# A change to a kernel

A Trainium2 kernel in Tile. Each change is traced through the code before it is run; then its result is given, and at the end why.

## The inputs

From the reference program:

~~~python
D_MODEL = 2048
BATCH = 1
SEQ = 512
DEPTH = 1
GLA_HEADS = 4
GLA_DK = 128
GLA_DV = 256
GLA_RANK = 16
GLA_TAU = 16.0
GLA_CHUNK = 64
DIFF_HEADS = 4
DIFF_DQK = 128
DIFF_DV = 2 * DIFF_DQK
Q_BLOCK = 128
D_FF = 5632
CONV_W = 3
EPS = 1e-6
GLA_QK = GLA_HEADS * GLA_DK
GLA_V = GLA_HEADS * GLA_DV
DIFF_QK = DIFF_HEADS * 2 * DIFF_DQK
DIFF_V = DIFF_HEADS * DIFF_DV
MIX_WIDTH = GLA_V + DIFF_V
IN_SPLITS = (GLA_QK, GLA_QK, GLA_V, GLA_V, GLA_RANK, DIFF_QK, DIFF_QK, DIFF_V)
IN_COLS = sum(IN_SPLITS)
kernel_name = 'hybrid_gla_diffattn_convffn'
_drawn_inputs = setup_inputs
def setup_inputs(seed: int = 0) -> dict:
    key = jax.random.key(seed)
    ks = jax.random.split(key, 20)
    nrm = lambda k, shape: jax.random.normal(k, shape, jnp.float32)
    gain = lambda k, n: 1.0 + 0.1 * nrm(k, (DEPTH, n))
    return {
        'x': nrm(ks[0], (BATCH, SEQ, D_MODEL)),
        'attn_pre_norm': gain(ks[1], D_MODEL),
        'w_in': nrm(ks[2], (DEPTH, D_MODEL, IN_COLS)) * D_MODEL ** -0.5,
        'w_alpha_up': nrm(ks[3], (DEPTH, GLA_RANK, GLA_QK)) * GLA_RANK ** -0.5,
        'b_alpha': 0.1 * nrm(ks[4], (DEPTH, GLA_QK)),
        'gla_norm': gain(ks[5], GLA_DV),
        'lambda_q1': 0.1 * nrm(ks[6], (DEPTH, DIFF_DQK)),
        'lambda_k1': 0.1 * nrm(ks[7], (DEPTH, DIFF_DQK)),
        'lambda_q2': 0.1 * nrm(ks[8], (DEPTH, DIFF_DQK)),
        'lambda_k2': 0.1 * nrm(ks[9], (DEPTH, DIFF_DQK)),
        'diff_norm': gain(ks[10], DIFF_DV),
        'w_o': nrm(ks[11], (DEPTH, MIX_WIDTH, D_MODEL)) * MIX_WIDTH ** -0.5,
        'attn_post_norm': gain(ks[12], D_MODEL),
        'ffn_pre_norm': gain(ks[13], D_MODEL),
        'w_ffn_in': nrm(ks[14], (DEPTH, D_MODEL, 2 * D_FF)) * D_MODEL ** -0.5,
        'conv_w': nrm(ks[15], (DEPTH, CONV_W, D_FF)) * CONV_W ** -0.5,
        'conv_b': 0.02 * nrm(ks[16], (DEPTH, D_FF)),
        'w_ffn_out': nrm(ks[17], (DEPTH, D_FF, D_MODEL)) * D_FF ** -0.5,
        'ffn_post_norm': gain(ks[18], D_MODEL),
    }
def setup_inputs(seed=0):
    import zlib
    import numpy as np
    out = dict(_drawn_inputs(seed))
    spreads = {}
    factors = {'conv_b': 4.942}
    for name, (base, spread) in spreads.items():
        noise = np.random.default_rng([zlib.crc32(name.encode()), seed]).standard_normal(out[name].shape)
        drawn = base * np.exp(spread * noise) if base else spread * noise
        out[name] = __import__('jax').numpy.asarray(drawn.astype(out[name].dtype))
    for name, factor in factors.items():
        out[name] = (out[name] * factor).astype(out[name].dtype)
    return out
~~~

## The kernel

This version passes the check below. Parts that the changes do not touch are left out, as marked.

~~~python
import math
from contextlib import ExitStack
import concourse.bass as bass
import concourse.tile as tile
from concourse import mybir
from concourse.masks import make_identity
from concourse._compat import with_exitstack
F32 = mybir.dt.float32
F32R = mybir.dt.float32r
U8 = mybir.dt.uint8
AF = mybir.ActivationFunctionType
ALU = mybir.AluOpType
AX = mybir.AxisListType
PSUM = bass.MemoryType.PSUM
P = 128
D = 2048
S = 512
NT = S // P
KT = D // P
EPS = 1e-6
GH, GDK, GDV, RANK = 4, 128, 256, 16
TAU = 16.0
DH, DQK, DDV = 4, 128, 256
DFF = 5632
# ... lines 25 to 27 left out
GR = 1024
# ... lines 29 to 32 left out
def hybrid_layer(ctx: ExitStack, tc: tile.TileContext, x, attn_pre_norm, w_in, w_alpha_up, b_alpha,
# ... lines 34 to 39 left out
    w_o3 = w_o[0].rearrange("(k p) c -> p k c", p=P)
    w_f3 = w_ffn_in[0].rearrange("(k p) c -> p k c", p=P)
    w_y3 = w_ffn_out[0].rearrange("(k p) c -> p k c", p=P)
    def dma(o, i):
        return nc.sync.dma_start(out=o, in_=i)
# ... lines 45 to 49 left out
    tt = nc.vector.tensor_tensor
    ts = nc.vector.tensor_scalar
    stt = nc.vector.scalar_tensor_tensor
    mm = nc.tensor.matmul
    small = ctx.enter_context(tc.tile_pool(name="small", bufs=8))
    const = ctx.enter_context(tc.tile_pool(name="const", bufs=1))
    psm = ctx.enter_context(tc.tile_pool(name="psm", bufs=4, space=PSUM))
    psa = ctx.enter_context(tc.tile_pool(name="psa", bufs=4, space=PSUM))
    wpool = ctx.enter_context(tc.tile_pool(name="w", bufs=6))
# ... lines 59 to 64 left out
    ah = const.tile([P, NT, KT, P], F32R, name="ah")
    al = const.tile([P, NT, KT, P], F32R, name="al")
    def bank(pool=None):
        return (pool or psa).tile([P, 512], F32, name="bank", tag="bank")
    SHIFT = {0: 0, 64: 16, -64: 112}
    small_pools = []
    side = [64]
    def narrow_place():
        side[0] = -side[0]
        return side[0]
    fill = []
    pace = [0.0, 0.0]
# ... lines 77 to 86 left out
    def drain():
        while fill:
            for _ in fill.pop(0):
                pass
    def load(src, a):
        raw = wpool.tile([P, GR], F32, name="raw", tag="raw", bufs=4)
        dma(raw.rearrange("p (a b) -> p a b", a=a), src)
        return raw
    def granule(src, a, raw=None, spare=None, place=0):
        if raw is None:
            raw = load(src, a)
        if spare in small_pools:
            hi, lo = (spare.tile([P, GR], F32R, name=v, tag="split") for v in ("whi", "wlo"))
        else:
            o = SHIFT[place]
            hi, lo = ((spare or wpool).tile([P, GR + 128], F32R, name=v, tag="split")[:, o:o + GR]
                      for v in ("whi", "wlo"))
        act(hi, raw, AF.Copy)
        tt(lo, raw, hi.bitcast(F32), ALU.subtract)
        r = "p (a b) -> p a b"
        return hi.rearrange(r, a=a), lo.rearrange(r, a=a)
# ... lines 108 to 110 left out
        r = small.tile([P, width], F32, name="rs", tag="rs")
        nc.gpsimd.tensor_tensor(r, t, nhalf[:, :width], ALU.pow)
        return r
    def split(hi, lo, src):
        act(hi, src, AF.Copy)
        tt(lo, src, hi.bitcast(F32), ALU.subtract)
# ... lines 117 to 124 left out
    def bcast_row(tile_ap, row):
        dma(tile_ap, row.partition_broadcast(P))
    def mm_t(banks, g, w, t0, t1, first=0, last=KT // 4 - 1, some=range(4)):
        for i in some:
            n = i // 2
            for k in (2 * (i % 2), 2 * (i % 2) + 1):
                kk = 4 * g + k
                wh = w[0][:, k, n * P:(n + 1) * P]
                wl = w[1][:, k, n * P:(n + 1) * P]
# ... lines 134 to 138 left out
    def proj_t(w3, col, emit, order=tuple(range(KT // 4))):
        banks = [bank(psm) for _ in range(2)]
# ... lines 141 to 147 left out
    def mm_n(banks, t, g, w, first=None, last=None):
# ... lines 149 to 155 left out
    def proj_n(w3, col, emit, order=tuple(range(KT)), first=0, banks=None, seq=tuple(range(KT // 2)), upto=KT // 2):
        if banks is None:
            banks = [bank(psm) for _ in range(NT)]
        for i in range(first, upto):
            g = seq[i]
            w = granule(w3[:, order[2 * g]:order[2 * g] + 2, col:col + 512], 2)
            for t in range(NT):
                mm_n(banks, t, g, w, i == 0, i == KT // 2 - 1)
                if i == KT // 2 - 1:
                    emit(t, banks[t])
            step()
        return banks
# ... lines 168 to 170 left out
    def load_t(src, a):
        raw = room["rt"].tile([P, GR], F32, name="rt", tag="rt", bufs=room.get("bufs", 4))
        dma(raw.rearrange("p (a b) -> p a b", a=a), src)
        return raw
    class Unit:
        def __init__(self, a, block, prods, chain, out, narrow=True):
# ... lines 177 to 179 left out
        def run(self, seg, op, raws):
            c = seg[0]
            if seg[1] == "0":
                self.banks[c] = self.chain(c)
            for g in range(2):
                turn[0] += 1
                hl = granule(None, self.a, raws[g], spare=sp3 if sp3 and turn[0] % 4 == 0 else None,
                             place=narrow_place() if self.narrow else 0)
                self.prods(self.banks[c], op, g, hl, seg[1] == "0")
                step()
        def more(self, raws, j):
            for g in range(2):
                nc.gpsimd.dma_start(out=raws[g].rearrange("p (a b) -> p a b", a=self.a),
                                    in_=self.block(0, j, g), accum_op=ALU.add)
        def ahead(self):
            self.e = [room["rt"].tile([P, GR], F32, name="rt", tag="rt", bufs=4) for _ in range(2)]
            self.begin()
            for g in range(2):
                dma(self.e[g].rearrange("p (a b) -> p a b", a=self.a), self.block(1, 1, g))
            self.more(self.e, 1)
        def begin(self):
            self.t = [load_t(self.block(0, 0, g), self.a) for g in range(2)]
        def x0(self):
            if self.t is None:
                self.begin()
            self.run("x0", "a11", self.t)
            self.more(self.t, 1)
# ... lines 207 to 212 left out
        def z0(self):
            if not self.x_done:
                self.out("x0", self.banks["x"])
            self.run("z0", "s5", self.t)
            self.out("z0", self.banks["z"])
        def fetch(self):
            self.b22 = [load(self.block(1, 1, g), self.a) for g in range(2)]
        def y0(self):
            if self.b22 is None:
                self.fetch()
            for g in range(2):
                tt(self.t[g], self.t[g], self.b22[g], ALU.add)
            self.run("y0", "s2", self.t)
            self.out("y0", self.banks["y"])
        def z1(self):
            self.run("z1", "s3", self.b22)
            if not self.x_done:
                self.e = self.b22
                self.more(self.e, 1)
            self.out("z1", self.banks["z"])
        def fetch21(self):
            self.b21 = [load(self.block(1, 0, g), self.a) for g in range(2)]
        def x1(self):
            if self.b21 is None:
                self.fetch21()
            self.run("x1", "a12", self.b21)
            self.out("x1", self.banks["x"])
        def y1(self):
            self.run("y1", "s7", self.e)
            self.out("y1", self.banks["y"])
            for g in range(2):
                tt(self.t[g], self.t[g], self.b21[g], ALU.add)
        def y2(self):
            self.run("y2", "a22", self.t)
            self.out("y2", self.banks["y"])
    NOW = dict(skip_group_check=True)
    HK = KT // 2
    part = {"a11": (0, 0), "a12": (0, 1), "s7": (1, 0), "a22": (1, 1)}
    up = {}
    for n, (i, j) in part.items():
        up[n] = tuple(v[:, 2 * i:2 * i + 2, HK * j:HK * (j + 1), :] for v in (ah, al))
    def up_room(pool):
        for n in ("s5", "s2", "s3"):
            up[n] = tuple(pool.tile([P, 2, HK, P], F32R, name=f"{n}{v}", bufs=1) for v in "hl")
    def up_prods(b, op, g, w, start):
        sh, sl = up[op]
        for n in range(2):
            o = b[:, 256 * n:256 * (n + 1)].rearrange("p (t c) -> p t c", c=P)
            for k in range(4):
                wh = w[0][:, k, n * P:(n + 1) * P]
                wl = w[1][:, k, n * P:(n + 1) * P]
                kk = 4 * g + k
                mm(o, wh, sh[:, :, kk, :], start=start and kk == 0 and n == 0, stop=False, **NOW)
                mm(o, wh, sl[:, :, kk, :], start=False, stop=False, **NOW)
                mm(o, wl, sh[:, :, kk, :], start=False, stop=kk == HK - 1, **NOW)
    def token_prods(b, op, g, w, start):
        sh, sl = up[op]
        for n in range(2):
            o = b[:, 256 * n:256 * (n + 1)]
            for k in range(4):
                kk = 4 * g + k
                wh, wl = (v[:, k, :] for v in w)
                mm(o, sh[:, n, kk, :], wh, start=start and kk == 0 and n == 0, stop=False, **NOW)
                mm(o, sh[:, n, kk, :], wl, start=False, stop=False, **NOW)
                mm(o, sl[:, n, kk, :], wh, start=False, stop=kk == HK - 1, **NOW)
    def seven(ch):
        return bank(psa if ch == "y" else psm)
    def quarters(quad, copy, done):
        p1 = []
        def out(seg, v):
            if seg == "x0":
                p1.append(copy())
                act(p1[0], v, AF.Copy)
            elif seg == "z0":
                tt(quad(1, 1), v, p1[0], ALU.subtract)
            elif seg == "y0":
                stt(quad(0, 1), v, -1.0, p1[0], ALU.mult, ALU.subtract)
            elif seg == "z1":
                tt(quad(0, 1), quad(0, 1), v, ALU.add)
            elif seg == "x1":
                act(quad(0, 0), v, AF.Copy)
            elif seg == "y1":
                tt(quad(1, 1), quad(1, 1), v, ALU.subtract)
                done(1)
            elif seg == "y2":
                tt(quad(1, 0), v, p1[0], ALU.add)
                done(0)
        return lambda seg, b: out(seg, b.rearrange("p (n t) -> p n t", n=2))
    dram = ctx.enter_context(tc.tile_pool(name="dram", bufs=1, space=bass.MemoryType.DRAM))
    gqd, gkd, bd, dqd, dkd = ([dram.tile([P, 2, S], F32, name=f"{n}{i}") for i in range(m)]
                              for n, m in (("gqd", 2), ("gkd", 2), ("bd", 2), ("dqd", 4), ("dkd", 4)))
    gvd, dvd = ([dram.tile([P, NT, 256], F32, name=f"{n}{h}") for h in range(4)] for n in ("gvd", "dvd"))
# ... lines 305 to 310 stand in the diff
    start = ExitStack()
    sa = start.enter_context(tc.tile_pool(name="sa", bufs=2, side="right"))
    small_pools.append(sa)
    def big8(name):
        return sa.tile([P, 2048], F32, name=name, tag="big8", bufs=5)
    def first_half(c):
        gb = big8("gb")
        jb = sa.tile([P, GR], F32, name="jb", bufs=1)
        xts = [big8("xt") for _ in range(NT)]
        H2 = [slice(1024 * i, 1024 * (i + 1)) for i in range(2)]
        H4 = [slice(512 * i, 512 * (i + 1)) for i in range(4)]
        rs, raws, w = {}, {}, {}
        banks = [bank(psm) for _ in range(NT)]
        col = C_GV + 512 * c
        def load_x(t):
            for i in range(2):
                dma(xts[t][:, H2[i]], x2[t * P:(t + 1) * P, H2[i]])
        def load_w(*gs):
            for g in gs:
                raws[g] = load(w_in3[:, 2 * g:2 * g + 2, col:col + 512], 2)
        def weights(g):
            w[g] = granule(None, 2, raws[g], spare=sa if g == 3 else None)
        def square(t):
            ss = small.tile([P, 2], F32, name="ss2", tag="ss2", bufs=4)
# ... lines 335 to 337 left out
            nc.gpsimd.tensor_tensor(sm, ss[:, 0:1], ss[:, 1:2], ALU.add)
            rs[t] = rsqrt_mean(sm, D)
        def scale(t, *ps):
            for i in ps:
                stt(xts[t][:, H4[i]], xts[t][:, H4[i]], rs[t], gb[:, H4[i]], ALU.mult, ALU.mult)
# ... lines 343 to 345 left out
        def prods(t, *gs):
            for g in gs:
                mm_n(banks, t, g, w[g])
        load_x(0)
        bcast_row(gb[:, H2[0]], attn_pre_norm[0, H2[0]])
# ... lines 351 to 355 left out
        bcast_row(gb[:, H2[1]], attn_pre_norm[0, H2[1]])
        square(0)
        scale(0, 0, 1)
        weights(0)
        turn(0, 0, 1)
        weights(1)
        weights(2)
        square(1)
        prods(0, 0, 1)
        scale(1, 0, 1)
        prods(0, 2)
        weights(3)
        turn(1, 0, 1)
        square(2)
        prods(0, 3)
# ... lines 371 to 393 left out
        banks = first_half(0)
    sa.tile([P, 120], F32, name="pad", bufs=1)
# ... lines 396 to 398 left out
    so = early.enter_context(tc.tile_pool(name="so", bufs=1, side="right", reuse_waits="tile"))
    room["rt"] = rq = sums.enter_context(tc.tile_pool(name="rq", bufs=4, reuse_waits="tile"))
    mb = sums.enter_context(tc.tile_pool(name="mb", bufs=2, reuse_waits="tile"))
    mp = sums.enter_context(tc.tile_pool(name="mp", bufs=2, reuse_waits="tile"))
    up_room(so)
    so.tile([P, 120], F32, name="pad", bufs=1)
# ... lines 405 to 501 left out
    def s7_sums():
        for i in range(2):
            r = pair_tile("s7r").rearrange("p n (k c) -> p (n k) c", c=P)
            s7raw.append(r)
            parts = [[v[:, 2 * n + i, :HK, :].bitcast(F32) for v in (ah, al)] for n in range(2)]
# ... lines 507 to 511 left out
    def mixer_sums():
# ... lines 513 to 516 left out
        def put(n, i):
            split(up[n][0][:, i], up[n][1][:, i], q[i])
        def add(t, r, c, i, op):
            for v in (ah, al):
                tt(t, t, part_of(v, r, c, i), op)
# ... lines 522 to 537 left out
    def mix_unit(cols2, dsts, prods, store=dma):
        st = {}
        T = [slice(0, 256), slice(256, 512)]
        by_token = prods is token_prods
        def block(i, j, g):
            return w_in3[:, HK * i + 4 * g:HK * i + 4 * g + 4, cols2[j]:cols2[j] + 256]
# ... lines 544 to 553 left out
        def done(j):
# ... lines 555 to 564 left out
    pace[0] = 2.5
    proj_n(w_in3, C_GV, gv_out, first=4, banks=banks)
    drain()
# ... lines 568 to 570 left out
    pace[0], pace[1] = 0.5, 0.0
# ... lines 572 to 582 left out
    for i, u in enumerate(units):
# ... lines 584 to 589 left out
        if nxt is None:
            early.close()
            ga = mixer.enter_context(tc.tile_pool(name="ga", bufs=2, side="right", reuse_waits="tile"))
            u.fetch21()
            gla_in[0] = gla_load(0)
        if i == 0:
            drain()
# ... lines 597 to 614 left out
    drain()
    sums.close()
    mc = mixer.enter_context(tc.tile_pool(name="mc", bufs=2, reuse_waits="tile"))
    now, agenda = [0], {}
    def spawn(gen, at):
        agenda.setdefault(max(math.ceil(at), now[0]), []).append(gen)
    def tick():
        for gen in agenda.pop(now[0], []):
            wait = next(gen, None)
            if wait is not None:
                agenda.setdefault(now[0] + wait, []).append(gen)
        now[0] += 1
    def tg(name):
        return mc.tile([P, S], F32, name=name, tag="tg", bufs=4)
# ... lines 629 to 658 left out
        stt(qe.rearrange(V, n=nb), dv[:, :, hs:], SG, q.rearrange(V, n=nb)[:, :, hs:], ALU.mult, ALU.mult)
# ... lines 660 to 668 left out
    def gla_tail(h):
# ... lines 670 to 693 left out
        st, last = None, None
        for c in range(5):
# ... lines 696 to 721 left out
            last = go, rsqrt_mean(ss, GDV)
            yield STATE_EVERY - 1
    def query_block(h, qb):
# ... lines 725 to 765 left out
        tt(r2, ls[1], lam, ALU.mult)
        p, p1 = ps[0][0], ps[1][0]
        ts(p1[:, :nk], p1[:, :nk], r2, None, ALU.mult)
        stt(p[:, :nk], p[:, :nk], ls[0], p1[:, :nk], ALU.mult, ALU.subtract)
        yield 2
        tb = bank()
# ... lines 772 to 775 left out
        act(aT[:, :nk], tb[:, :nk], AF.Copy)
        yield 2
        po = bank()
        for j in range(qb + 1):
            mm(po[:, :DDV], aT[:, j * P:(j + 1) * P], vs[h][:, j, :], start=j == 0, stop=j == qb)
        yield 1
        on = mc.tile([P, DDV], F32, name="on", tag="on", bufs=2)
        tt(on, po[:, :DDV], dnb, ALU.mult)
# ... lines 784 to 787 left out
        act(on, on, AF.Copy, scale=r)
        yield 2
        ob = bank()
# ... lines 791 to 793 left out
        o = mc.tile([P, 2, P], F32, name="do", tag="do", bufs=2)
        act(o, ob[:, :2 * P].rearrange("p (j c) -> p j c", j=2), AF.Copy)
        dma(dod[h][:, :, qb * P:(qb + 1) * P], o)
        if qb == NT - 1:
            heads_done[1] = h + 1
    def gated_row(c, t):
        sg = ga.tile([P, S], F32, name="sg", tag="sg", bufs=3)
        dma(sg, sgd[c][:, t, :])
        o = mc.tile([P, S], F32, name="ro", tag="ro", bufs=2)
        dma(o, god[c][:, t, :])
        yield 3
        tt(o, o, sg, ALU.mult)
        yield 2
        b = bank()
        for j in range(4):
            nc.tensor.transpose(b[:, j * P:(j + 1) * P], o[:, j * P:(j + 1) * P], ident)
        bv = b.rearrange("p (k c) -> p k c", k=4)
        k = slice(8 + 4 * c, 12 + 4 * c)
        yield 1
        act(ah[:, t, k, :], bv, AF.Copy)
        yield 1
        tt(al[:, t, k, :], bv, ah[:, t, k, :].bitcast(F32), ALU.subtract)
    def reload(h):
        assert heads_done[1] > h
        rows = [row("dr", dod[h][:, n, :]).rearrange("p (t c) -> p t c", c=P) for n in range(2)]
        yield 3
        for n in range(2):
            act(ah[:, :, 2 * h + n, :], rows[n], AF.Copy)
# ... lines 822 to 827 stand in the diff
        dma(t, o)
        yield 1
    def gate(c, t, b):
        sg = mc.tile([P, S], F32, name="sg", tag="ro", bufs=2) if (c, t) == (0, 3) else (
            ga.tile([P, S], F32, name="sg", tag="gr", bufs=6) if c else ga.tile([P, S], F32, name="sg", tag="sg", bufs=3))
        act(sg, b, AF.Sigmoid)
        yield 1
        tt(sg, sg, b, ALU.mult)
        dma(sgd[c][:, t, :], sg)
    heads_done = [0, 0]
    gran = []
    def plan_t(col, dst, order):
        banks = []
        def run(i, q, w):
            if not banks:
                banks.extend(bank(psm) for _ in range(2))
            mm_t(banks, order[i], w, 0, NT, order[0], order[-1], (q,))
            if i == 3 and q % 2:
                spawn(held_rows(dst[:, q // 2, :], banks[q // 2]), now[0] + 1)
        for i, g in enumerate(order):
            gran.append((w_in3[:, 4 * g:4 * g + 4, col:col + 256], 4, lambda q, w, i=i: run(i, q, w)))
    def plan_n(w3, col, seq, order=tuple(range(KT)), done=None):
        banks = []
        def run(i, q, w):
            if not banks:
                banks.extend(bank(psm) for _ in range(NT))
            mm_n(banks, q, seq[i], w, i == 0, i == KT // 2 - 1)
            if i == KT // 2 - 1:
                spawn(done(q, banks[q]), now[0] + (2 if q == 0 else 1))
        for i, g in enumerate(seq):
            gran.append((w3[:, order[2 * g]:order[2 * g] + 2, col:col + 512], 2, lambda q, w, i=i: run(i, q, w)))
        return banks
    LATE = (4, 5, 6, 7, 0, 1, 2, 3)
    FIRST = (0, 1, 4, 5, 2, 6, 7, 3)
    order = [(s + 8) % 16 for s in range(KT)]
    for h in range(STRASSEN_HEADS, DH):
        plan_t(C_DQ + 256 * h, dqd[h], (2, 3, 0, 1) if h == STRASSEN_HEADS else (0, 1, 2, 3))
        plan_t(C_DK + 256 * h, dkd[h], (0, 1, 2, 3))
# ... lines 866 to 873 stand in the diff
    spawn(rows_of(1), 8)
    for h in range(GH):
        t0 = 1 + 8 * h * GLA_EVERY
        spawn(gla_head(h), t0)
        for li in range(len(LEVELS)):
            spawn(gla_level(h, li), t0 + (li + 1) * GLA_EVERY)
        spawn(gla_tail(h), t0 + 7 * GLA_EVERY + 1)
    for i in range(DH * NT):
        spawn(query_block(i // NT, i % NT), 3 + i * BLOCK_EVERY)
# ... lines 883 to 888 stand in the diff
    def high(i):
        src, a, _ = gran[i]
        raw = load(src, a)
        hi, lo = (wpool.tile([P, GR + 128], F32R, name=n, tag="split")[:, :GR] for n in ("whi", "wlo"))
        act(hi, raw, AF.Copy)
        splits[i] = [x.rearrange("p (a b) -> p a b", a=a) for x in (hi, lo)] + [hi, lo, raw]
    def low(i):
        _, _, hi, lo, raw = splits[i]
        tt(lo, raw, hi.bitcast(F32), ALU.subtract)
# ... lines 898 to 906 stand in the diff
        while agenda:
            tick()
        spawn(reload(DH - 1), now[0])
        while agenda:
            tick()
    mixer.close()
    x1d = [dram.tile([P, D], F32, name=f"x1d{t}") for t in range(NT)]
    wo, rw, ws = ExitStack(), ExitStack(), ExitStack()
    wp = wo.enter_context(tc.tile_pool(name="wo", bufs=1, reuse_waits="tile"))
    m = wp.tile([P, 4, NT * S], F32, name="m")
    ssm = wp.tile([P, NT, 32], F32, name="ssm")[:, :, :5]
    g1 = {}
    def gain_row(c):
        g1[c] = wp.tile([P, S], F32, name="g1", tag="g1", bufs=2)
        bcast_row(g1[c], attn_post_norm[0, 512 * c:512 * (c + 1)])
    gain_row(0)
    gain_row(1)
    rwp = rw.enter_context(tc.tile_pool(name="rw", bufs=2, side="right", reuse_waits="tile"))
    room.update(rt=rwp, bufs=2)
    def m_row(t):
        return m[:, :, S * t:S * (t + 1)]
    def by_column(v):
        return v.rearrange("p (c x) -> p c x", c=4)
    def evac_m(c, t, b):
# ... lines 931 to 966 stand in the diff
            return w_o3[:, k0:k0 + 4, 512 * c + 256 * j:512 * c + 256 * (j + 1)]
        mt = m[:, c, :].rearrange("p (t e) -> p t e", t=NT)
        p1 = rwp.tile([P, 2, 256], F32, name="p1", bufs=1)
        jk = rwp.tile([P, 2, 256], F32, name="jk7", bufs=1)
        rwp.tile([P, 120], F32, name="pad", bufs=1)
        def quad(h, j):
            return mt[:, 2 * h:2 * h + 2, 256 * j:256 * (j + 1)]
        def gain(h, j, v):
            g = g1[c][:, None, 256 * j:256 * (j + 1)].to_broadcast([P, 2, 256])
            for n in range(2):
                act(jk[:, n, :], v[:, n, :], AF.Square, accum_out=ssm[:, 2 * h + n, c + j:c + j + 1])
            tt(quad(h, j), v, g, ALU.mult)
        def out(seg, b):
# ... lines 980 to 985 stand in the diff
                stt(quad(0, 1), v, -1.0, p1, ALU.mult, ALU.subtract)
# ... lines 987 to 1044 stand in the diff
            nc.vector.reduce_sum(ss, ssm[:, t, :], axis=AX.X)
            rs[t] = rsqrt_mean(ss, D)
        def residual(t):
            stt(m_row(t), m_row(t), rs[t], by_column(xr[t]), ALU.mult, ALU.add)
            dma(by_column(x1d[t]), m_row(t))
        def square(t):
            ss = small.tile([P, 1], F32, name="ss", tag="ss")
            act(by_column(xr[t]), m_row(t), AF.Square, accum_out=ss)
            rs[t] = rsqrt_mean(ss, D)
# ... lines 1054 to 1070 stand in the diff
        scale(0)
        prods(1, 1, 2, 3, 4, 5, 6, 7)
        evac(1)
        turn(0, 0, 1)
        residual(1)
        turn(0, 2, 3)
        square(1)
        scale(1)
        prods(2, 1, 2, 3, 4, 5, 6, 7)
        evac(2)
        turn(1, 0, 1)
        residual(2)
        turn(1, 2, 3)
        square(2)
        prods(3, 1, 2, 3, 4, 5, 6, 7)
        weights_f(wa, 0, 0)
        weights_f(wa, 0, 1)
        scale(2)
        evac(3)
        weights_f(wa, 0, 2)
# ... lines 1091 to 1108 stand in the diff
            mm_t(ba, g, wa[g], 2, 4)
        bb2 = [bank() for _ in range(2)]
        for g in range(3):
            mm_t(bb2, g, wb[g], 2, 4)
        weights_f(wb, DFF, 3)
        mm_t(bb, 3, wb[3], 0, 2)
# ... lines 1115 to 1120 stand in the diff
    rp = ctx.enter_context(tc.tile_pool(name="rp", bufs=4, reuse_waits="tile"))
    fp = ctx.enter_context(tc.tile_pool(name="fa", bufs=2, reuse_waits="tile"))
    sums = ExitStack()
    so = sums.enter_context(tc.tile_pool(name="so", bufs=1, reuse_waits="tile"))
    ud0 = dram.tile([P, 4, S], F32, name="ud0")
    SN = ("a11", "a12", "a22", "s5", "s2", "s7", "s3")
    sd = [{n: dram.tile([P, 2, S], F32, name=f"sd{c}{n}") for n in SN} for c in range(NG // 2)]
    def pair_tile():
        return fp.tile([P, 2, S], F32, name="u", tag="u", bufs=6)
    def flat_tile():
        return pair_tile().rearrange("p n t -> p (n t)")
    def conv(c, b, f):
        act(c, b, AF.Identity, bias=conv_col(3, f), scale=conv_col(2, f))
        stt(c[:, 1:], b[:, :S - 1], conv_col(1, f), c[:, 1:], ALU.mult, ALU.add)
        stt(c[:, 2:], b[:, :S - 2], conv_col(0, f), c[:, 2:], ALU.mult, ALU.add)
        act(c, c, AF.Gelu_apprx_tanh)
    def first_pair(pr):
        c = pair_tile()
        def emit_a(n, b):
            conv(c[:, n, :], b, 2 * pr + n)
        def emit_b(n, b, b2=None):
            s = c[:, n, :]
            if b2 is None:
                tt(s, s, b, ALU.mult)
            else:
                tt(s[:, :2 * P], s[:, :2 * P], b[:, :2 * P], ALU.mult)
                tt(s[:, 2 * P:], s[:, 2 * P:], b2[:, 2 * P:], ALU.mult)
# ... lines 1148 to 1152 left out
        else:
            proj_t(w_f3, 256 * pr, emit_a)
            proj_t(w_f3, DFF + 256 * pr, emit_b)
        dma(ud0[:, 2 * pr:2 * pr + 2, :], c)
    room.update(rt=rp, bufs=4)
# ... lines 1158 to 1160 left out
    def up_sums():
        for i in range(2):
            def blk(r, c):
                return [v[:, 2 * r + i, HK * c:HK * (c + 1), :].bitcast(F32) for v in (ah, al)]
            a11, a12, a21, a22 = blk(0, 0), blk(0, 1), blk(1, 0), blk(1, 1)
# ... lines 1166 to 1168 left out
            tt(q, a21[0], a22[0], ALU.subtract)
            tt(q, q, a21[1], ALU.add)
            tt(q, q, a22[1], ALU.subtract)
            split(up["s5"][0][:, i], up["s5"][1][:, i], q)
            yield
            tt(q, q, a11[0], ALU.subtract)
            tt(q, q, a11[1], ALU.subtract)
            split(up["s2"][0][:, i], up["s2"][1][:, i], q)
            yield
            tt(q, q, a12[0], ALU.add)
            tt(q, q, a12[1], ALU.add)
            split(up["s3"][0][:, i], up["s3"][1][:, i], q)
# ... lines 1181 to 1189 left out
    pace[0] = 1.0
    first_pair(1)
    drain()
    def up_unit(gi, br):
        col0 = DFF * br + 512 * gi
        T = [slice(0, 256), slice(256, 512)]
        st = {}
        def block(i, j, g):
            return w_f3[:, HK * i + 4 * g:HK * i + 4 * g + 4, col0 + 256 * j:col0 + 256 * (j + 1)]
# ... lines 1199 to 1204 left out
        def done(j):
# ... lines 1206 to 1219 left out
    def token_sums(gi, u0, u1):
        c, i = (gi - 1) // 2, (gi - 1) % 2
        T = [slice(0, 256), slice(256, 512)]
        a11, a21, a12, a22 = u0[:, :, T[0]], u0[:, :, T[1]], u1[:, :, T[0]], u1[:, :, T[1]]
        def put(n, src):
            dma(sd[c][n][:, i, :].rearrange("p (n t) -> p n t", n=2), src)
        def add(n, x, y, op):
            t = fp.tile([P, 2, 256], F32, name=n, tag="p1" if gi == NG - 1 and n in ("s7", "s3") else "sum", bufs=2)
            tt(t, x, y, op)
            put(n, t)
            return t
# ... lines 1231 to 1233 left out
        s5 = add("s5", a21, a22, ALU.subtract)
        s2 = add("s2", s5, a11, ALU.subtract)
# ... lines 1236 to 1241 left out
    def stage(c, n):
        raw = staged[c, n] = ff.tile([P, GR], F32, name="st", tag="st", bufs=4)
# ... lines 1244 to 1248 left out
    def down_prods(b, op, g, w, start):
        sh, sl = (piece(v, *place[op]) for v in (ah, al))
# ... lines 1251 to 1262 left out
    def down_unit(c, cb):
        def block(i, j, g):
            gi = 2 * c + 1 + g
            col = 1024 * cb + 512 * j
            return w_y3[:, 4 * gi + 2 * i:4 * gi + 2 * i + 2, col:col + 512]
        def chain(ch):
            return [bank(psm if ch == "x" else psa) for _ in range(2)]
        def out(seg, b):
            for j in range(2):
# ... lines 1272 to 1274 left out
                half, col, sign = {"z0": (1, 1, 1), "y0": (0, 1, -1), "z1": (0, 1, 1), "x1": (0, 0, 1),
                                   "y1": (1, 1, -1), "y2": (1, 0, 1)}[seg]
                into(quarter(acc[2 * half + j], 2 * cb + col), b[j], sign, c == 0 and seg in ("z0", "y0", "x1", "y2"))
        return Unit(2, block, down_prods, chain, out, narrow=False)
    ups = [up_unit(gi, br) for gi in range(1, NG) for br in range(2)]
    for i, u in enumerate(ups):
# ... lines 1281 to 1286 left out
        if nxt is None:
            sums.close()
            ff = ctx.enter_context(tc.tile_pool(name="ff", bufs=2, reuse_waits="tile"))
# ... lines 1290 to 1326 left out
    for i, u in enumerate(downs):
# ... lines 1328 to 1332 left out
        first = i % 2 == 0
# ... lines 1334 to 1357 left out
    def ffn_out_weights(gi, c):
        return [granule(w_y3[:, 4 * gi + 2 * q:4 * gi + 2 * q + 2, 512 * c:512 * (c + 1)], 2,
                        spare=sp3 if (c, q) == (3, 1) else None) for q in range(2)]
    def ffn_out_part(us, gr, t, c):
        b = bank()
        for k in range(4):
            uh, ul = us[k]
            hi, lo = gr[k // 2]
# ... lines 1366 to 1371 left out
    def gain(t, c, eng):
        a = quarter(acc[t], c)
        jk = fp.tile([P, S], F32, name="jk6", tag="p1", bufs=2)
        act(jk, a, AF.Square, accum_out=ssf[t][:, c:c + 1])
        eng.tensor_tensor(a, a, quarter(g3, c), ALU.mult)
    def last_group(gi, us):
# ... lines 1378 to 1387 left out
        rs = {}
        x1 = {t: v[:, h].rearrange("p k c -> p (k c)").bitcast(F32)
# ... lines 1390 to 1392 left out
        def finish(t, *ps):
            for i in ps:
                sl = slice(512 * i, 512 * (i + 1))
# ... lines 1396 to 1399 left out
                elif i % 2:
                    sl = slice(512 * i - 512, 512 * (i + 1))
# ... lines 1402 to 1418 left out
    for q, at in enumerate(((3, 1), (0, 0))):
        raw = ff.tile([P, GR], F32, name="st", tag="st", bufs=4)
        dma(raw, ud0[:, 2 * q:2 * q + 2, :].rearrange("p n t -> p (n t)"))
        hi, lo = (piece(v, *at) for v in (ah, al))
# ... lines 1423 to 1430 left out
def kernel(**inputs):
# ... lines 1432 to 1438 left out
    for name in _INS:
        a = _np.ascontiguousarray(inputs[name])
        arrays[f"in_{name}_dram"] = a
        args.append(nc.dram_tensor(f"in_{name}_dram", a.shape, _mybir.dt.from_np(a.dtype), kind="ExternalInput").ap())
    for i, (shape, dtype) in enumerate(_OUTS):
        dt = _mybir.dt.from_np(_np.dtype(dtype))
        args.append(nc.dram_tensor(f"out_{i}_dram", shape, dt, kind="ExternalOutput").ap())
# ... lines 1446 to 1450 left out
~~~

## The check

Each version is built for the chip and then run in the instruction-level simulator with its race detector on. The run must end, and the outputs must be finite and agree with the reference within bounds. A version can fail by a data race, a semaphore race, a deadlock, NaN or inf, wrong values, a read of memory that it has not written, or a refusal by the build. The simulator fills memory that was never written with NaN and refuses most reads of bytes that still belong to an earlier tile. Tile gives a tile its slot at its first write; tiles of one tag take their slots in the order in which the code first writes them, while other ready work may be reordered; a deadlock over slots is found when the kernel is built.

## Change 1, to the kernel above

~~~diff
--- before.py
+++ after.py
@@ -305,6 +305,7 @@
     dod = [dram.tile([P, 2, S], F32, name=f"dod{h}") for h in range(DH)]
     god = [dram.tile([P, NT, 512], F32, name=f"god{c}") for c in range(2)]
     sgd = [dram.tile([P, NT, 512], F32, name=f"sgd{c}") for c in range(2)]
+    esd = {n: [dram.tile([P, S], F32, name=f"{n}e{i}") for i in range(2)] for n in ("s5", "s7")}
     a21d = [dram.tile([P, 2, HK, P], F32, name=f"a21{v}") for v in "hl"]
     mixer = ExitStack()
     mx1 = mixer.enter_context(tc.tile_pool(name="mx1", bufs=1))
@@ -822,6 +823,17 @@
         yield 1
         for n in range(2):
             tt(al[:, :, 2 * h + n, :], rows[n], ah[:, :, 2 * h + n, :].bitcast(F32), ALU.subtract)
+    def early_sums(n, i):
+        t = tg(n)
+        tv = t.rearrange("p (k x) -> p k x", x=P)
+        (a, b), (y, z) = ([v[:, 2 * h + i, HK * c:HK * c + 4, :].bitcast(F32) for v in (ah, al)]
+                          for h, c in {"s5": ((1, 0), (1, 1)), "s7": ((0, 0), (1, 0))}[n])
+        tt(tv, a, y, ALU.subtract)
+        yield 1
+        tt(tv, tv, b, ALU.add)
+        yield 1
+        tt(tv, tv, z, ALU.subtract)
+        dma(esd[n][i], t)
     def held_rows(t, b):
         o = ga.tile([P, S], F32, name="qs", tag="sg", bufs=3)
         act(o, b, AF.Copy)
@@ -866,8 +878,7 @@
     plan_n(w_in3, C_GG, LATE, done=lambda t, b: gate(0, t, b))
     plan_n(w_in3, C_GG + 512, tuple(range(8)), done=lambda t, b: gate(1, t, b))
     END = 4 * len(gran)
-    banks = plan_n(w_o3, 0, FIRST, order)
-    gran.pop()
+    banks = plan_n(w_o3, 0, FIRST, order, lambda t, b: unit_0(t, b))
     def rows_of(h):
         gla_in[h] = gla_load(h)
         yield 1
@@ -883,6 +894,9 @@
     for t in range(NT):
         spawn(gated_row(0, t), END - 10 + 3 * t)
         spawn(gated_row(1, t), END + 3 + 3 * t)
+    for k, n in enumerate(("s5", "s7")):
+        for i in range(2):
+            spawn(early_sums(n, i), END + 13 + 6 * k + 3 * i)
     for h, at in enumerate((END - 16, END - 10, END + 4)):
         spawn(reload(h), at)
     splits = {}
@@ -898,9 +912,9 @@
     with tc.manual_schedule(engines=IN_ORDER):
         high(0)
         low(0)
-        for i, (_, _, run) in enumerate(gran):
+        for i, (_, _, run) in enumerate(gran[:-1]):
             for q in range(4):
-                if i + 1 < len(gran) and q < 2:
+                if q < 2:
                     (high, low)[q](i + 1)
                 run(q, splits[i])
                 tick()
@@ -931,36 +945,38 @@
         i = c + (c > 2)
         tt(m[:, c, S * t:S * (t + 1)], b, g1[c], ALU.mult)
         act(b, b, AF.Square, accum_out=ssm[:, t, i:i + 1])
+    jobs = []
     def o_sums():
-        q, r = ([m[:, c, GR * i:GR * (i + 1)].rearrange("p (k x) -> p k x", x=P) for i in range(2)] for c in (2, 3))
-        def blk(h, c, i):
-            return [v[:, 2 * h + i, HK * c:HK * (c + 1), :].bitcast(F32) for v in (ah, al)]
-        def put(n, i):
-            split(up[n][0][:, i], up[n][1][:, i], q[i])
-        def add(n, i, parts, op):
-            for p in parts:
-                tt(q[i], q[i], p, op)
-            put(n, i)
-        for i in range(2):
-            (x0, x1), (y0, y1) = blk(1, 0, i), blk(1, 1, i)
-            tt(q[i], x0, y0, ALU.subtract)
-            tt(q[i], q[i], x1, ALU.add)
-            tt(q[i], q[i], y1, ALU.subtract)
-            put("s5", i)
-            yield
-        for i in range(2):
-            add("s2", i, blk(0, 0, i), ALU.subtract)
-            yield
-        for i in range(2):
-            add("s3", i, blk(0, 1, i), ALU.add)
-            yield
-        for i in range(2):
-            (x0, x1), (y0, y1) = blk(0, 0, i), blk(1, 0, i)
-            tt(r[i], x0, y0, ALU.subtract)
-            tt(r[i], r[i], x1, ALU.add)
-            tt(r[i], r[i], y1, ALU.subtract)
-            s7o.append(r[i])
-            yield
+        q, r = ([m[:, c, GR * i:GR * (i + 1)].rearrange("p (k x) -> p k x", x=P) for i in range(2)] for c in (3, 2))
+        def blk(h, c, i, k=slice(0, HK)):
+            return [v[:, 2 * h + i, HK * c:HK * (c + 1), :][:, k].bitcast(F32) for v in (ah, al)]
+        def put(n, i, v):
+            def run():
+                split(up[n][0][:, i], up[n][1][:, i], v)
+            jobs.append(run)
+        def rest(t, x, y):
+            def run():
+                tt(t, x[0], y[0], ALU.subtract)
+                tt(t, t, x[1], ALU.add)
+                tt(t, t, y[1], ALU.subtract)
+            jobs.append(run)
+        def add(t, x, op):
+            jobs.append(lambda: tt(t, t, x, op))
+        K = slice(4, HK)
+        for n, v, x, y in (("s5", q, (1, 0), (1, 1)), ("s7", r, (0, 0), (1, 0))):
+            for i in range(2):
+                dma(v[i][:, :4], esd[n][i].rearrange("p (k x) -> p k x", x=P))
+                rest(v[i][:, K], blk(*x, i, K), blk(*y, i, K))
+            if n == "s5":
+                for i in range(2):
+                    put(n, i, v[i])
+        for n, c, op in (("s2", 0, ALU.subtract), ("s3", 1, ALU.add)):
+            for i in range(2):
+                for x in blk(0, c, i):
+                    add(q[i], x, op)
+                put(n, i, q[i])
+                if n == "s3":
+                    put("s7", i, r[i])
     def o_unit(c):
         def block(i, j, g):
             k0 = HK * (1 - i) + 4 * g
@@ -980,6 +996,8 @@
             v = b.rearrange("p (n t) -> p n t", n=2)
             if seg == "x0":
                 act(p1, v, AF.Copy)
+            elif seg == "x1":
+                gain(0, 0, v)
             elif seg == "z0":
                 tt(quad(1, 1), v, p1, ALU.subtract)
             elif seg == "y0":
@@ -987,58 +1005,131 @@
             elif seg == "z1":
                 tt(quad(0, 1), quad(0, 1), v, ALU.add)
                 gain(0, 1, quad(0, 1))
-            elif seg == "x1":
-                gain(0, 0, v)
             elif seg == "y1":
                 tt(quad(1, 1), quad(1, 1), v, ALU.subtract)
                 gain(1, 1, quad(1, 1))
             elif seg == "y2":
                 tt(quad(1, 0), v, p1, ALU.add)
                 gain(1, 0, quad(1, 0))
-        return Unit(4, block, token_prods, seven, out)
-    s7o = []
-    proj_n(w_o3, 0, lambda t, b: evac_m(0, t, b), order, first=7, banks=banks, seq=FIRST)
+        return block, out
+    def unit_0(t, b):
+        evac_m(0, t, b)
+        yield 1
+    def unit_1(t, b):
+        evac_m(1, t, b)
+        yield 1
+    def plain(i, ahead):
+        for q in range(4):
+            if q < 2:
+                ahead(q)
+            gran[i][2](q, splits[i])
+            tick()
+            if q != 1:
+                spare_job()
+    def o_plain():
+        first = len(gran) - 1
+        plan_n(w_o3, 512, tuple(range(8)), order, done=unit_1)
+        last = len(gran) - 1
+        o_sums()
+        for i in range(first, last):
+            plain(i, lambda q: (high, low)[q](i + 1) if i + 1 < last else seven_prep(0, q))
+            if i == first + 1:
+                gain_row(2)
+        seven_half(0, lambda q: seven_prep(1, q), spare_job)
+        seven_half(1, lambda q: (high, low)[q](last), spare_job)
+        ow["more"](ow["t"], 0, 1)
+        ow["b21"]()
+        ow["b22"]()
+        plain(last, lambda q: seven_prep(2, q))
+    def rt_pair():
+        return [rwp.tile([P, GR], F32, name="rt", tag="rt", bufs=2) for _ in range(2)]
+    ow = {}
+    def seven_plan(c):
+        block, out = o_unit(c)
+        ow.update(out=out, t=rt_pair(), w={}, bank={})
+        def fetch(v, i, j):
+            for g in range(2):
+                dma(v[g].rearrange("p (a b) -> p a b", a=4), block(i, j, g))
+        def raws():
+            return [wpool.tile([P, GR], F32, name="raw", tag="raw", bufs=4) for _ in range(2)]
+        def more(v, i, j):
+            for g in range(2):
+                nc.gpsimd.dma_start(out=v[g].rearrange("p (a b) -> p a b", a=4), in_=block(i, j, g), accum_op=ALU.add)
+        def b21():
+            ow["b21"] = raws()
+            fetch(ow["b21"], 1, 0)
+        def b22():
+            ow["b22"] = raws()
+            fetch(ow["b22"], 1, 1)
+        ow.update(b21=b21, b22=b22, more=more)
+        fetch(ow["t"], 0, 0)
+    SEGS = (("x0", "a11", "t"), ("z0", "s5", "t"), ("y0", "s2", "t"), ("z1", "s3", "b22"), ("x1", "a12", "b21"),
+            ("y1", "s7", "b22"), ("y2", "a22", "t"))
+    def seven_prep(i, part):
+        src = ow[SEGS[i // 2][2]][i % 2]
+        if part == 0:
+            o = SHIFT[narrow_place()]
+            hi, lo = (wpool.tile([P, GR + 128], F32R, name=n, tag="split")[:, o:o + GR] for n in ("whi", "wlo"))
+            act(hi, src, AF.Copy)
+            ow["w"][i] = hi, lo
+        else:
+            hi, lo = ow["w"][i]
+            tt(lo, src, hi.bitcast(F32), ALU.subtract)
+            ow["w"][i] = [v.rearrange("p (a b) -> p a b", a=4) for v in (hi, lo)]
+    def seven_half(i, ahead, *do):
+        seg, op, _ = SEGS[i // 2]
+        if seg[1] == "0" and i % 2 == 0:
+            ow["bank"][seg[0]] = bank(psm if seg[0] == "z" else psa)
+        b, g, w = ow["bank"][seg[0]], i % 2, ow["w"][i]
+        sh, sl = up[op]
+        for n in range(2):
+            if n == 0:
+                for f in do:
+                    f()
+            if ahead is not None:
+                ahead(n)
+            o = b[:, 256 * n:256 * (n + 1)]
+            for k in range(4):
+                kk = 4 * g + k
+                wh, wl = (v[:, k, :] for v in w)
+                mm(o, sh[:, n, kk, :], wh, start=seg[1] == "0" and kk == 0 and n == 0, stop=False, **NOW)
+                mm(o, sh[:, n, kk, :], wl, start=False, stop=False, **NOW)
+                mm(o, sl[:, n, kk, :], wh, start=False, stop=kk == HK - 1, **NOW)
+            tick()
+    def seven_out(seg):
+        ow["out"](seg, ow["bank"][seg[0]])
+    def add_to_t(g, v):
+        tt(ow["t"][g], ow["t"][g], v[g], ALU.add)
+    def spare_job():
+        if jobs:
+            jobs.pop(0)()
+    pools = {}
+    def room_for_last():
+        ws.close()
+        pools["sp2"] = wo.enter_context(tc.tile_pool(name="sp2", bufs=8, reuse_waits="tile"))
+        small_pools.append(pools["sp2"])
+        pools["xr"] = wo.enter_context(tc.tile_pool(name="wx", bufs=2, reuse_waits="tile"))
+    def room_for_norm():
+        rw.close()
+        wg = wo.enter_context(tc.tile_pool(name="wg", bufs=1, side="right", reuse_waits="tile"))
+        pools["g2"] = wg.tile([P, D], F32, name="g2")
+        wg.tile([P, 120], F32, name="pad")
+        bcast_row(pools["g2"], ffn_pre_norm[0])
     up_room(ws.enter_context(tc.tile_pool(name="ws", bufs=1, reuse_waits="tile")))
     for v, d in zip((ah, al), a21d):
         dma(d, v[:, 2:4, :HK, :].bitcast(F32))
-    fill.append(o_sums())
-    pace[0], pace[1] = 1.0, 0.0
-    ou = o_unit(2)
-    proj_n(w_o3, 512, lambda t, b: evac_m(1, t, b), order)
-    drain()
-    gain_row(2)
-    ou.x0()
-    for i, r in enumerate(s7o):
-        split(up["s7"][0][:, i], up["s7"][1][:, i], r)
-    ou.z0()
-    ou.y0()
-    ou.z1()
-    ws.close()
-    sp2 = wo.enter_context(tc.tile_pool(name="sp2", bufs=8, reuse_waits="tile"))
-    small_pools.append(sp2)
-    wx = wo.enter_context(tc.tile_pool(name="wx", bufs=2, reuse_waits="tile"))
-    gain_row(3)
-    ou.x1()
-    ou.y1()
-    for v, d in zip((ah, al), a21d):
-        nc.gpsimd.dma_start(out=v[:, 2:4, :HK, :].bitcast(F32), in_=d)
-    ou.y2()
-    rw.close()
-    wg = wo.enter_context(tc.tile_pool(name="wg", bufs=1, side="right", reuse_waits="tile"))
-    g2 = wg.tile([P, D], F32, name="g2")
-    wg.tile([P, 120], F32, name="pad")
-    bcast_row(g2, ffn_pre_norm[0])
+    seven_plan(2)
     def to_ffn():
-        banks = [bank(psm) for _ in range(NT)]
+        banks = []
         w, wa, wb, xr, rs = {}, {}, {}, {}, {}
         def weights(g):
             s = 2 * LATE[g]
-            w[g] = granule(w_o3[:, order[s]:order[s] + 2, 1536:2048], 2, spare=sp2 if g > 3 else None)
+            w[g] = granule(w_o3[:, order[s]:order[s] + 2, 1536:2048], 2, spare=pools["sp2"] if 0 < g < 5 else None)
         def prods(t, *gs):
             for g in gs:
                 mm_n(banks, t, LATE[g], w[g], g == 0, g == KT // 2 - 1)
         def evac(t):
-            xr[t] = wx.tile([P, D], F32, name="xr", tag="xr", bufs=2)
+            xr[t] = pools["xr"].tile([P, D], F32, name="xr", tag="xr", bufs=2)
             dma(xr[t], x2[t * P:(t + 1) * P, :])
             evac_m(3, t, banks[t])
             ss = small.tile([P, 1], F32, name="ss", tag="ss")
@@ -1054,17 +1145,56 @@
         def scale(t):
             for i in range(4):
                 sl = slice(512 * i, 512 * (i + 1))
-                stt(xr[t][:, sl], m[:, i, S * t:S * (t + 1)], rs[t], g2[:, sl], ALU.mult, ALU.mult)
+                stt(xr[t][:, sl], m[:, i, S * t:S * (t + 1)], rs[t], pools["g2"][:, sl], ALU.mult, ALU.mult)
         def turn(t, *ps):
             for i in ps:
                 transpose_into_act(xr[t][:, 512 * i:512 * (i + 1)], t, 4 * i, 4)
         def weights_f(d, c0, g, spare=None):
             d[g] = granule(w_f3[:, 4 * g:4 * g + 4, c0:c0 + 256], 4, spare=spare, place=narrow_place())
-        for g in range(KT // 2):
-            weights(g)
-        for t in range(NT):
-            prods(t, 0)
-        prods(0, 1, 2, 3, 4, 5, 6, 7)
+        t = ow["t"]
+        b21, b22 = ow["b21"], ow["b22"]
+        def half(i, *do):
+            seven_half(i, lambda q: seven_prep(i + 1, q), *do)
+        seven_out("x0")
+        while jobs:
+            spare_job()
+        half(2, lambda: add_to_t(0, b22))
+        half(3, lambda: add_to_t(1, b22))
+        gain_row(3)
+        half(4, lambda: seven_out("z0"))
+        half(5, lambda: add_to_t(0, b21))
+        half(6, lambda: seven_out("y0"))
+        ow["more"](b22, 0, 1)
+        half(7, lambda: add_to_t(1, b21))
+        room_for_last()
+        half(8, lambda: seven_out("z1"))
+        half(9)
+        half(10, lambda: seven_out("x1"))
+        seven_half(11, lambda q: q or weights(0))
+        for v, d in zip((ah, al), a21d):
+            nc.gpsimd.dma_start(out=v[:, 2:4, :HK, :].bitcast(F32), in_=d)
+        banks.extend(bank(psm) for _ in range(NT))
+        prods(0, 0)
+        seven_out("y1")
+        prods(1, 0)
+        seven_prep(12, 0)
+        seven_prep(12, 1)
+        prods(2, 0)
+        weights(1)
+        prods(3, 0)
+        half(12)
+        weights(2)
+        seven_half(13, None)
+        weights(3)
+        weights(4)
+        seven_out("y2")
+        weights(5)
+        prods(0, 1, 2, 3)
+        weights(6)
+        prods(0, 4, 5)
+        weights(7)
+        prods(0, 6, 7)
+        room_for_norm()
         evac(0)
         residual(0)
         square(0)
@@ -1091,18 +1221,18 @@
         ba = [bank(psm) for _ in range(2)]
         bb = [bank(psm) for _ in range(2)]
         mm_t(ba, 0, wa[0], 0, 2)
-        weights_f(wa, 0, 3, sp2)
+        weights_f(wa, 0, 3, pools["sp2"])
         residual(3)
         turn(2, 0, 1, 2, 3)
         square(3)
         mm_t(ba, 1, wa[1], 0, 2)
         mm_t(ba, 2, wa[2], 0, 2)
         scale(3)
-        weights_f(wb, DFF, 0, sp2)
+        weights_f(wb, DFF, 0, pools["sp2"])
         mm_t(ba, 3, wa[3], 0, 2)
         turn(3, 0, 1, 2, 3)
-        weights_f(wb, DFF, 1, sp2)
-        weights_f(wb, DFF, 2, sp2)
+        weights_f(wb, DFF, 1, pools["sp2"])
+        weights_f(wb, DFF, 2, pools["sp2"])
         for g in range(3):
             mm_t(bb, g, wb[g], 0, 2)
         for g in range(4):
@@ -1115,6 +1245,7 @@
         mm_t(bb2, 3, wb[3], 2, 4)
         return ba, list(zip(bb, bb2))
     with tc.manual_schedule(engines=IN_ORDER):
+        o_plain()
         ba, bb = to_ffn()
     wo.close()
     NG = NF // 4
~~~

### Trace

**1. Hunks in order.**
- New DRAM tiles `esd`, four of [P, 512].
- `early_sums`: one `tg` slot of `mc`, reads `ah`/`al`, writes `esd`.
- `plan_n(w_o3, 0, FIRST, ...)` keeps all eight granules. Four early sums are spawned at END+13, 16, 19 and 22. The loop runs `gran[:-1]`.
- `o_sums` becomes a list of jobs; q moves to `m[:, 3]`, r to `m[:, 2]`, and `esd` is read back.
- `o_unit` returns `block, out`. New names include `plain`, `o_plain`, `seven_plan`, `seven_prep`, `seven_half`, `room_for_last` and `room_for_norm`, using `rt`, `raw`, `split`, `psm` and `psa`.
- `to_ffn` interleaves halves 2 to 13 with the last projection; `sp2` now serves granules 1 to 4.

**2. Early sums: are the operands final?** For s5, `HK*c:HK*c+4` gives k 0..3 and 8..11 of token tiles 2 and 3. k 0..3 come from `reload(0)` and `reload(1)`, spawned at END-16 and END-10, each taking four ticks. k 8..11 come from `gated_row(0, t)`, whose t=3 starts at END-1 and issues its last `tt` at END+6. The first early sum is at END+13. For s7, blocks (0,0) and (1,0) need k 0..3 only. The remaining seven w_o granules give 28 ticks and the last sum ends by END+24. A sum holds its `tg` tile for two ticks, with starts three apart, so the four slots are not strained by these sums.

**3. The kept granule.** FIRST ends in 3, so its weight rows are `order[6:8]`= 14, 15 and its k are 6, 7, which belong to head 3. The truncated loop still calls `high(i + 1)` and `low` for that index at its last trip. The matmuls run in `o_plain`, after the printed `spawn(reload(DH - 1), ...)` has been drained. `unit_0` is reached through a lambda only at i=7, by when it is defined.

**4. PSUM banks in `psm` (4).** At the last unit_0 granule, with start tick N, evacuations are set for N+2, N+2, N+3 and N+4. The tick after q=2 issues t=0 and t=1, the tick after q=3 issues t=2, and the next granule's q=0 tick issues t=3. Unit_1's four banks are first written one per q, so each finds a slot whose reader is already issued. After `plain(last)` the same timing holds: z, first written in half 2, takes a bank already evacuated, and t=3 is evacuated in half 2's first tick. `to_ffn` takes four banks after half 11; z was read last at half 8.

**5. `psa`.** x and y hold two of four. x lives from half 0 to `seven_out("x1")` at half 10; y from half 4 to `seven_out("y2")`, which precedes the transposes. Only the first matmul of each "0" segment (kk=0, n=0) has start. By the Trainium skill's PSUM page that clears the whole bank's written bits, so the n=1 columns overwrite and later segments accumulate. y0 is read at half 6 before half 10 adds, and y1 before half 12.

**6. Does `put("s7")` destroy operands of unit_1?** `part["s7"]` = (1, 0), that is tiles 2 and 3, k 0..7 of `ah`/`al`. Jobs: s5 rests 2, s5 puts 2, s7 rests 2, s2 six, s3 eight: 20 in all. The first s7 put is job 16. Each `plain` calls `spare_job` three times, so job 16 falls in the sixth `plain`, after q=0. The first `plain` is unit_0's last granule, so the sixth is unit_1's granule 4. Its sequence is 0..7 and a granule covers two k, so k 0..7 were used by granules 0..3; granule 4 starts at k 8. The line `plan_n(w_o3, 512, tuple(range(8)), ...)` closes this. The body of `mm_n` is left out, but `order[2 * g]` pairs the granule with k 2g and 2g+1.

**7. The copy of that block.** `dma(d, v[:, 2:4, :HK, :])` is traced before any put, and the s7 rests (jobs 5, 6) precede job 16. The restore follows half 11, the last use of s7. The prods before it do not need it; the first users of k<8 on tiles 2 and 3 are `prods(2, 1, ...)`, later. Tile tracks these DMA orders.

**8. The sums in `m`.** r sits in column 2, which `seven_out("z0")` overwrites in half 4; `while jobs: spare_job()` empties the list before half 2. q in column 3 is free before `evac(0)`. Halves k 0..3 come from `esd`, k 4..7 from `rest`, so each [8, 128] block is wholly written. Job s2 precedes s3 and s5 is copied out before both.

**9. Weight operands.** t is split for halves 0 and 1, then gains block (0,1), and is split for 2 and 3. `add_to_t(0, b22)` at half 2 precedes prep 4 (half 3); t[1] gains b22 at half 3, before prep 5 (half 4) and after prep 3 (half 2). b21 is added at halves 5 and 7, after preps 4 and 5. `ow["more"](b22, 0, 1)` follows prep 7 and the b22 adds, and precedes prep 10. Prep 12 therefore reads the four-block sum the removed `y1` also made.

**10. Slots.** `raw` has four: b21 and b22 take all after `low(last)`. Weights(0) loads at half 11, when b21's final read (prep 9) is issued. `split` has three pairs: at half 12 they are w[0], 12 and 13; w[0] was consumed by `prods(0..3, 0)`, and weights 5 to 7 come after half 13. `sp2` has four pairs for granules 1 to 4, later reused by wa[3] and wb[0..2]. No load waits on a release issued after it.

**11. Pools and gain rows.** `ws.close()` comes after half 7, the last use of s3; `rw.close()` after the y2 output, the last use of p1 and jk, and so after prep 13 in half 12, the last use of t. `gain_row(2)` follows evac_m(0, 3), and `gain_row(3)` follows half 3, after evac_m(1, 3). Can pools open inside the manual schedule? The Trainium skill does not say, and no printed line forbids it.

**12. Calls and operands.** `q or weights(0)` calls once, at q=0. The deferred jobs take their values as parameters of `put`, `rest` and `add`. New vector operations read at most one PSUM tensor, and `ssm` columns 0 to 4 are each filled for every tile.

**13. Weighing.** No fault was met. The riskiest new access is the s7 put into live `ah` columns during unit_1; job 16 landing in granule 4 closes it. The forecast is a pass, with residual doubt over pools opened within the manual schedule and unseen `tg` users.

Verdict before the run: it passes the check (chance of passing: 82 in 100).

### Result

The version passed the check. It also gave the right result on a Trainium2 chip.

## Why change 1 passed

A near version read memory that it had not written, or went out of bounds:

~~~text
RuntimeError: Attempt to read data for psum tensor bank_7314 (id: 224) accessed memory that's potentially conflicting with
  - bank_6815 (line 68, id: 217)
~~~

From that version to this one:

~~~diff
--- before.py
+++ after.py
@@ -976,6 +976,5 @@
                     add(q[i], x, op)
                 put(n, i, q[i])
-            if n == "s2":
-                for i in range(2):
+                if n == "s3":
                     put("s7", i, r[i])
     def o_unit(c):
@@ -1043,5 +1042,4 @@
         ow["b22"]()
         plain(last, lambda q: seven_prep(2, q))
-        gain_row(3)
     def rt_pair():
         return [rwp.tile([P, GR], F32, name="rt", tag="rt", bufs=2) for _ in range(2)]
@@ -1081,5 +1079,5 @@
     def seven_half(i, ahead, *do):
         seg, op, _ = SEGS[i // 2]
-        if seg[1] == "0":
+        if seg[1] == "0" and i % 2 == 0:
             ow["bank"][seg[0]] = bank(psm if seg[0] == "z" else psa)
         b, g, w = ow["bank"][seg[0]], i % 2, ow["w"][i]
@@ -1163,4 +1161,5 @@
         half(2, lambda: add_to_t(0, b22))
         half(3, lambda: add_to_t(1, b22))
+        gain_row(3)
         half(4, lambda: seven_out("z0"))
         half(5, lambda: add_to_t(0, b21))
~~~

The easiest place to break is the PSUM tile that a segment keeps over its two halves. In `seven_half`, only kk=0 with n=0 of a "0" segment carries `start`. The odd half runs kk=4..7 with `start` false, so it must continue the bank its even half opened. `if seg[1] == "0" and i % 2 == 0:` keeps this right: the bank is made once and `ow["bank"]` serves both halves.

The near version tested only `seg[1] == "0"`. Halves 1, 3 and 5 then took a fresh `bank` and accumulated into it with no start. By the Trainium skill's PSUM page, a matmul without `first_mm` adds where the written bit is set, so the product depends on old contents. The message fits: the read of `bank_7314` hits bytes still belonging to `bank_6815`. Which of the odd halves 1, 3 and 5 this was is not printed. The other two differences, the places of `put("s7", i, r[i])` and of `gain_row(3)`, ask for no PSUM tile, so they do not account for this message. The earlier place of the s7 puts was a second fault: they were jobs 13 and 14, in unit_1's granule 3, whose matmuls on tiles 2 and 3 still had to read k 6 and 7; that effect was not run to an output. The fresh bank would also have dropped the kk=0..3 products from `seven_out`; that effect was not run to an output. The deciding rule, one tile per accumulation group, follows from the code and that page; the refusal itself comes from the message.

The trace in hindsight. The forecast was right. Steps 4 and 5 decided it: one bank each for x, y and z, kept over all of its segments, with `start` only at kk=0, n=0 of the "0" segment. They stated those lifetimes without quoting `i % 2 == 0`, the test that makes them true.

One phrase is false. Step 7 says "The prods before it do not need it"; the `a21d` restore stands ahead of `banks.extend` and of `prods(0, 0)`, so no `prods` call precedes it. Step 8 is also loose: at three jobs a `plain`, the 20 jobs end in the seventh of nine `plain` calls, so `while jobs: spare_job()` finds the list already empty; that the list is empty before half 2 still holds.

The other counts hold on recount: 20 jobs, the first s7 put as job 16 in granule 4, 28 ticks, early sums at END+13 to END+22. Step 6 leaned on the left-out body of `mm_n`. The pass settles step 11's doubt about pools opened inside the manual schedule, and the closing doubt about unseen `tg` users.

To carry over. When an accumulation is cut into halves issued by separate calls, check that the PSUM tile is requested only once, ahead of the `start` matmul, and that every later call reuses that tile.
